# A change to a kernel

A Trainium2 kernel in Tile for eight cores. Each change is traced through the code before it is run; then its result is given, and at the end why.

## The inputs

From the reference program:

~~~python
D_MODEL = 1024
BATCH = 1
SEQ = 1024
DEPTH = 1
CHUNK = 64
MEM_LEN = 256
CONV_DIM = D_MODEL
CONV_WIDTH = 3
SB_HEADS = 16
SB_HEAD_DIM = 64
SB_DIM = SB_HEADS * SB_HEAD_DIM
SB_BLOCK = 128
X_HEADS = 4
X_HEAD_DIM = 256
X_DIM = X_HEADS * X_HEAD_DIM
N_BRANCH = 3
D_FF = 4 * D_MODEL
EPS = 1e-6
IN_SPLITS = [CONV_DIM, CONV_DIM, CONV_DIM, SB_DIM, SB_DIM, SB_DIM, X_DIM, N_BRANCH * D_MODEL]
IN_COLS = int(sum(IN_SPLITS))
kernel_name = "hybrid_conv_stickbreaking_memxattn_block"
_drawn_inputs = setup_float32
def setup_float32(seed: int = 0) -> dict:
    key = jax.random.key(0)
    ks = jax.random.split(key, 20)
    f32 = jnp.float32
    def nrm(k, shape, fan_in):
        return jax.random.normal(k, shape, f32) * (fan_in ** -0.5)
    def gain(k, shape):
        return 1.0 + 0.02 * jax.random.normal(k, shape, f32)
    L = DEPTH
    return {
        "x": jax.random.normal(ks[0], (BATCH, SEQ, D_MODEL), f32),
        "mem": jax.random.normal(ks[1], (BATCH, MEM_LEN, D_MODEL), f32),
        "g_mix": gain(ks[2], (L, D_MODEL)),
        "g_mem": gain(ks[3], (L, D_MODEL)),
        "w_in": nrm(ks[4], (L, D_MODEL, IN_COLS), D_MODEL),
        "conv_w": nrm(ks[5], (L, CONV_WIDTH, CONV_DIM), CONV_WIDTH),
        "w_conv_out": nrm(ks[6], (L, CONV_DIM, D_MODEL), CONV_DIM),
        "w_sb_out": nrm(ks[7], (L, SB_DIM, D_MODEL), SB_DIM),
        "q_norm_g": gain(ks[8], (L, X_HEAD_DIM)),
        "k_norm_g": gain(ks[9], (L, X_HEAD_DIM)),
        "w_mem_kv": nrm(ks[10], (L, D_MODEL, 2 * X_DIM), D_MODEL),
        "w_x_out": nrm(ks[11], (L, X_DIM, D_MODEL), X_DIM),
        "w_out": nrm(ks[12], (L, D_MODEL, D_MODEL), D_MODEL),
        "g_mlp": gain(ks[13], (L, D_MODEL)),
        "w_up": nrm(ks[14], (L, D_MODEL, D_FF), D_MODEL),
        "w_down": nrm(ks[15], (L, D_FF, D_MODEL), D_FF),
    }
def setup_float32(seed=0):
    import zlib
    import numpy as np
    out = dict(_drawn_inputs(seed))
    spreads = {}
    factors = {'g_mix': 2.896, 'g_mem': 8.0, 'q_norm_g': 8.0, 'k_norm_g': 8.0, 'g_mlp': 12.154}
    for name, (base, spread) in spreads.items():
        noise = np.random.default_rng([zlib.crc32(name.encode()), seed]).standard_normal(out[name].shape)
        drawn = base * np.exp(spread * noise) if base else spread * noise
        out[name] = __import__('jax').numpy.asarray(drawn.astype(out[name].dtype))
    for name, factor in factors.items():
        out[name] = (out[name] * factor).astype(out[name].dtype)
    return out
def setup_inputs():
    return {k: jnp.asarray(v).astype(jnp.bfloat16) for k, v in setup_float32(0).items()}
~~~

## The kernel

This version passes the check below.

~~~python
import concourse.bass as bass
import concourse.tile as tile
from concourse import mybir
from concourse.masks import make_identity
BF = mybir.dt.bfloat16
F16 = mybir.dt.float16
F32 = mybir.dt.float32
ACT = mybir.ActivationFunctionType
ALU = mybir.AluOpType
AX = mybir.AxisListType
GROUPS = [list(range(8))]
EPS = 1e-6
ZMAX = 44.0
NBIG = 15
NBIG2 = 3
FILL = [(1, 1), (1, 1), (2, 1), (2, 1), (1, 1), (1, 1)] + [(2, 1)] * 8
def input_shard_spec():
    eight = ("core_a", "core_b", "hbm")
    return {
        "w_mem_kv": (None, None, eight),
        "conv_w": (None, None, eight),
        "x": (None, eight, None),
    }
def kernel(tc, ins, outs):
    nc = tc.nc
    ENG = mybir.EngineType
    with tc.manual_schedule(engines={ENG.PE, ENG.Activation, ENG.DVE, ENG.Pool, ENG.SP}):
        _kernel(tc, nc, ins, outs)
def _kernel(tc, nc, ins, outs):
    x = ins["x"][0]
    mem = ins["mem"][0]
    w_in = ins["w_in"][0]
    out = outs[0][0]
    chain = []
    def after(d, first):
        tc.add_manual_dep(
            d.ins, first.ins.name,
            mybir.DependencyInfo(mybir.DependencyClass.Sync, mybir.DependencyReason.DATA),
            reason="pace the loads",
        )
    pace = [3]
    def load(depth=0, **dma):
        d = nc.sync.dma_start(**dma)
        depth = depth or pace[0]
        if len(chain) >= depth:
            after(d, chain[-depth])
        chain.append(d)
    with (
        tc.tile_pool(name="const", bufs=1) as const,
        tc.tile_pool(name="keep", bufs=1) as keep,
        tc.tile_pool(name="wbig", bufs=NBIG) as wbig,
    ):
        psum_cm = tc.tile_pool(name="psum", bufs=1, space=bass.MemoryType.PSUM)
        psum = psum_cm.__enter__()
        def ps(name, shape=(128, 512), dt=F32, tag="ps", bufs=3):
            return psum.tile(list(shape), dt, tag=tag, name=name, bufs=bufs)
        def slot(name, pool=wbig):
            return pool.tile([128, 4096], BF, tag="w", name=name)
        def whalf(t, src, h):
            src = src.rearrange("(k p) n -> p k n", p=128)
            v = t[:].rearrange("p (k n) -> p k n", k=4)
            for q in range(2):
                load(out=v[:, 2 * q : 2 * q + 2, :], in_=src[:, 4 * h + 2 * q : 4 * h + 2 * q + 2, :])
            return v
        def wdown(t, i, h):
            src = ins["w_down"][0][:, 256 * i : 256 * i + 256].rearrange("(k p) n -> p k n", p=128)
            v = t[:].rearrange("p (k n) -> p k n", k=16)
            for q in range(2):
                load(out=v[:, 8 * q : 8 * q + 8, :], in_=src[:, 16 * h + 8 * q : 16 * h + 8 * q + 8, :])
            return v
        kvall = slot("kvall")[:].rearrange("p (r f) -> p r f", r=8)
        wt = {}
        wt["w_x_out"] = [slot(f"w_x_out{h}") for h in range(2)]
        hT = [slot(f"hT{h}")[:].rearrange("p (r k t) -> p r k t", r=8, k=4) for h in range(2)]
        for nm in ("w_conv_out", "w_sb_out", "w_out"):
            wt[nm] = [slot(f"{nm}{h}") for h in range(2)]
        pa_cm = tc.tile_pool(name="pha", bufs=1)
        pa = pa_cm.__enter__()
        p0_cm = tc.tile_pool(name="p0", bufs=1)
        p0 = p0_cm.__enter__()
        warm = p0.tile([128, 512], BF, name="warm")
        nc.vector.memset(warm[:], 0.0)
        pwarm = ps("pwarm")
        def spin(n, cols=512):
            for _ in range(n):
                nc.tensor.matmul(pwarm[:, 0:cols], warm[:, 0:128], warm[:, 0:cols], start=True, stop=True)
        memt = [p0.tile([128, 1024], BF, name=f"memt{i}") for i in range(2)]
        nc.scalar.dma_start(out=memt[0][:], in_=mem[0:128, :])
        nc.scalar.preload_act_table_set("natural_log_exp_and_others")
        xown = p0.tile([128, 1024], BF, name="xown")
        load(out=xown[:], in_=x)
        vga = const.tile([16, 128], BF, name="vga")
        for i, nm in enumerate(("g_mix", "g_mem")):
            nc.sync.dma_start(out=vga[8 * i : 8 * i + 8, :], in_=ins[nm].rearrange("o (k p) -> (o k) p", p=128))
        load(out=memt[1][:], in_=mem[128:256, :])
        wkv = p0.tile([128, 8, 256], BF, name="wkv")
        load(out=wkv[:], in_=ins["w_mem_kv"][0].rearrange("(k p) n -> p k n", p=128))
        sp_id = nc.sync.partition_id()
        wg = {}
        def load_win(name, group, parts=1):
            t = pa.tile([128, 8, 128], BF, tag="win", name="w_" + name, bufs=7)
            n = 8 // parts
            for i in range(parts):
                load(
                    out=t[:, n * i : n * i + n],
                    in_=w_in[128 * n * i : 128 * n * i + 128 * n, bass.ds(sp_id * 128 + group * 1024, 128)].rearrange(
                        "(k p) n -> p k n", p=128
                    ),
                )
            wg[name] = t
        load_win("q", 3)
        load_win("k", 4, 2)
        k_loads = chain[-2:]
        load_win("v", 5)
        ident = const.tile([128, 128], BF, name="ident")
        make_identity(nc, ident[:])
        vec = const.tile([15, 128], BF, name="vec")
        epsc = const.tile([128, 1], F32, name="epsc")
        nc.vector.memset(epsc[:], EPS)
        onesb = const.tile([128, 1], BF, name="onesb")
        nc.vector.memset(onesb[:], 1.0)
        tri = const.tile([128, 128], F16, name="tri")
        ones = const.tile([128, 128], F16, name="ones")
        msk = const.tile([128, 128], F32, name="msk")
        nc.vector.memset(ones[:], -1.0)
        nc.vector.memset(msk[:], ZMAX)
        gmix = const.tile([128, 16], F32, name="gmix")
        vcol = const.tile([128, 15], F32, name="vcol")
        gqk = const.tile([128, 2], F32, name="gqk")
        def rstd_of(pool, ss, n, width, name):
            r = pool.tile([128, width], F32, tag="rstd", name=name, bufs=4)
            nc.scalar.activation(out=r[:], in_=ss, func=ACT.Ln, scale=1.0 / n, bias=epsc[:])
            nc.scalar.activation(out=r[:], in_=r[:], func=ACT.Exp, scale=-0.5)
            return r
        ox = keep.tile([128, 8, 128], BF, name="ox")
        xoT = keep.tile([128, 8, 128], BF, name="xoT")
        mg = keep.tile([128, 8, 128], F32, name="mg")
        names = ("h0", "h1", "kv", "q", "g2", "u", "g0", "g1", "s")
        recv = {n: keep.tile([128, 8, 128], BF, name="recv_" + n)[:] for n in names[3:]}
        recv["kv"] = kvall
        for h in range(2):
            recv[f"h{h}"] = hT[h].rearrange("p r k t -> p r (k t)")
        qT = pa.tile([128, 1024], BF, name="qT")
        kT = pa.tile([128, 1024], BF, name="kT")
        vt = pa.tile([128, 8, 128], BF, name="vt")
        pay = pa.tile([128, 512], BF, name="pay")
        cc_cm = tc.collective(
            replica_groups=GROUPS, shared_outs=[recv[n] for n in names], sems=len(names) + 1, stream="a"
        )
        cc = cc_cm.__enter__()
        nc.gpsimd.dma_start(out=vec[8:10, :], in_=ins["q_norm_g"].rearrange("o (k p) -> (o k) p", p=128))
        nc.gpsimd.dma_start(out=vec[10:12, :], in_=ins["k_norm_g"].rearrange("o (k p) -> (o k) p", p=128))
        nc.gpsimd.dma_start(out=vec[0:8, :], in_=ins["g_mlp"].rearrange("o (k p) -> (o k) p", p=128))
        nc.gpsimd.dma_start(out=vec[12:15, :], in_=ins["conv_w"][0])
        def exchange(n, src, **how):
            sem = cc.sems[names.index(n)]
            local = cc.sems[-1] if n in ("h0", "h1") else None
            inc = cc.remote_dma_broadcast_einops(recv[n], src, remote_sem=sem, local_sem=local, **how)
            cc.wait_inc(sem, inc, acquire=[recv[n]])
        def a2a(n, src):
            exchange(n, src[:], rearrange="R P S F -> S P R F")
        spin(12, 256)
        pga = ps("pga", (128, 16), BF)
        nc.tensor.transpose(pga[:], vga[:], ident[0:16, 0:16])
        def stats(src, ss):
            junk = p0.tile([128, 1024], BF, tag="junk", name="junk", bufs=1)
            nc.scalar.activation(out=junk[:], in_=src[:], func=ACT.Square, accum_out=ss)
        def transp(src, dst, g, ks=range(8), tag="z"):
            pt = ps("pt", (128, 8, 128), BF, tag=tag, bufs=2 if tag == "z" else 3)
            for i, k in enumerate(ks):
                nc.tensor.transpose(pt[:, i, :], src[:, k * 128 : k * 128 + 128], ident[:])
            n = len(ks)
            if g is None:
                nc.scalar.activation(out=dst, in_=pt[:, 0:n, :], func=ACT.Copy)
            else:
                return nc.vector.tensor_tensor(
                    out=dst, in0=pt[:, 0:n, :], in1=g.unsqueeze(2).to_broadcast([128, n, 128]), op=ALU.mult
                )
        memT = p0.tile([128, 8, 256], BF, name="memT")
        mss = p0.tile([128, 2], F32, name="mss")
        oss = p0.tile([128, 2], F32, name="oss")
        orst = p0.tile([128, 1], F32, name="orst")
        ajunk = p0.tile([128, 1024], BF, name="ajunk")
        cut = 640
        nc.scalar.activation(out=ajunk[:, 0:cut], in_=xown[:, 0:cut], func=ACT.Square, accum_out=oss[:, 0:1])
        nc.vector.scalar_tensor_tensor(
            out=ajunk[:, cut:1024], in0=xown[:, cut:1024], scalar=1.0, in1=xown[:, cut:1024],
            op0=ALU.mult, op1=ALU.mult, accum_out=oss[:, 1:2],
        )
        nc.vector.tensor_scalar(
            out=oss[:, 1:2], in0=oss[:, 1:2], scalar1=1.0 / 1024, scalar2=EPS, op0=ALU.mult, op1=ALU.add
        )
        nc.vector.tensor_copy(out=gmix[:], in_=pga[:])
        nc.scalar.activation(out=orst[:], in_=oss[:, 0:1], func=ACT.Ln, scale=1.0 / 1024, bias=oss[:, 1:2])
        nc.scalar.activation(out=orst[:], in_=orst[:], func=ACT.Exp, scale=-0.5)
        hn = [p0.tile([128, 512], BF, name=f"hn{h}") for h in range(2)]
        hown = p0.tile([128, 8, 128], BF, name="hown")
        spin(16, 64)
        for h in range(2):
            nc.vector.tensor_scalar(
                out=hn[h][:], in0=xown[:, 512 * h : 512 * h + 512], scalar1=orst[:], scalar2=None, op0=ALU.mult
            )
        for h in range(2):
            pt = ps("pt", (128, 4, 128), BF, tag="z", bufs=2)
            for k in range(4):
                nc.tensor.transpose(pt[:, k, :], hn[h][:, k * 128 : k * 128 + 128], ident[:])
            if h == 0:
                t = nc.vector.tensor_tensor(
                    out=hown[:, 0:4, :], in0=pt[:], in1=gmix[:, 0:4].unsqueeze(2).to_broadcast([128, 4, 128]),
                    op=ALU.mult,
                )
                after(k_loads[0], t)
                for i in range(2):
                    stats(memt[i], mss[:, i : i + 1])
            else:
                for k in range(4):
                    nc.scalar.activation(
                        out=hown[:, 4 + k, :], in_=pt[:, k, :], func=ACT.Copy, scale=gmix[:, 4 + k : 5 + k]
                    )
            exchange(
                f"h{h}", hown[:, 4 * h : 4 * h + 4, :].rearrange("p k t -> p (k t)"), repeat="R P F -> S P R F"
            )
        nc.gpsimd.affine_select(
            out=tri[:], in_=ones[:], compare_op=ALU.is_ge, fill=0.0, base=0,
            pattern=[[-1, 128]], channel_multiplier=1,
        )
        nc.gpsimd.affine_select(
            out=msk[:], in_=msk[:], compare_op=ALU.is_gt, fill=-30000.0, base=0,
            pattern=[[1, 128]], channel_multiplier=-1,
        )
        load_win("xq", 6)
        for nm, g in (("ch", 0), ("cb", 1), ("cc", 2), ("g2", 9), ("g0", 7)):
            load_win(nm, g)
        W = {}
        W["w_x_out"] = [whalf(wt["w_x_out"][h], ins["w_x_out"][0], h) for h in range(2)]
        load_win("g1", 8)
        for nm in ("w_conv_out", "w_sb_out", "w_out"):
            W[nm] = [whalf(wt[nm][h], ins[nm][0], h) for h in range(2)]
        def wup_half(i, h, pool=wbig):
            return whalf(slot(f"wup{i}_{h}", pool), ins["w_up"][0][:, i * 1024 : i * 1024 + 1024], h)
        pace[0] = 2
        wup = [[wup_half(i, h) for h in range(2)] for i in range(4)]
        wdn = [[wdown(slot("wdn0_0"), 0, 0)], [], [], []]
        for i in range(2):
            t = transp(memt[i], memT[:, :, i * 128 : i * 128 + 128], gmix[:, 8:16], tag="z" if i else "ps")
        after(k_loads[1], t)
        rm = rstd_of(p0, mss[:], 1024, 2, "rm")
        pk = ps("pk", (128, 2, 256))
        buf = p0.tile([128, 2, 512], BF, name="buf")
        kvf = p0.tile([128, 2, 256], F32, name="kvf")
        kss = p0.tile([128, 2], F32, name="kss")
        kj = p0.tile([128, 256], BF, name="kj")
        for i in range(2):
            for k in range(8):
                nc.tensor.matmul(
                    pk[:, i, :], memT[:, k, i * 128 : i * 128 + 128], wkv[:, k, :], start=(k == 0), stop=(k == 7)
                )
            if i == 0:
                transp(xown, xoT[:], None)
        pv = ps("pv", (128, 15), BF)
        nc.tensor.transpose(pv[:, 0:15], vec[:], ident[0:15, 0:15])
        nc.vector.tensor_copy(out=vcol[:], in_=pv[:, 0:15])
        nc.vector.scalar_tensor_tensor(
            out=gqk[:], in0=vcol[:, 8:10], scalar=1.0 / 16.0, in1=vcol[:, 10:12], op0=ALU.mult, op1=ALU.mult
        )
        for i in range(2):
            nc.vector.tensor_scalar(
                out=kvf[:, i, :], in0=pk[:, i, :], scalar1=rm[:, i : i + 1], scalar2=None, op0=ALU.mult
            )
            nc.scalar.activation(out=kj[:], in_=kvf[:, i, :], func=ACT.Square, accum_out=kss[:, i : i + 1])
        nc.gpsimd.tensor_copy(out=buf[:, 1, :], in_=kvf[:].rearrange("p a b -> p (a b)"))
        rk = rstd_of(p0, kss[:], 256, 2, "rk")
        kn = p0.tile([128, 2, 256], BF, name="kn")
        for i in range(2):
            nc.vector.tensor_scalar(
                out=kn[:, i, :], in0=kvf[:, i, :], scalar1=rk[:, i : i + 1], scalar2=None, op0=ALU.mult
            )
        dv_id = nc.vector.partition_id()
        def kv_tail():
            pkt = ps("pkt", (128, 2, 256), BF)
            for i in range(2):
                for d in range(2):
                    nc.tensor.transpose(pkt[:, d, i * 128 : i * 128 + 128], kn[:, i, d * 128 : d * 128 + 128], ident[:])
            for d in range(2):
                nc.vector.tensor_scalar(
                    out=buf[:, 0, d * 256 : d * 256 + 256], in0=pkt[:, d, :], scalar1=gqk[:, d : d + 1],
                    scalar2=None, op0=ALU.mult,
                )
            nc.vector.tensor_copy(
                out=pay[:], in_=buf[:].rearrange("p a b -> p (a b)")[:, bass.ds((dv_id // 4) * 512, 512)]
            )
            cc.wait_inc(
                cc.sems[-1], 2 * nc.gpsimd.remote_dma_broadcast_local_sem_inc, acquire_for_writing=[hown[:]],
                block_collective=True,
            )
            exchange("kv", pay[:], repeat="R P F -> S P R F")
        def proj(name, j, done, p=None):
            p = ps("p_" + name)[:] if p is None else p
            def part(a):
                for k in range(4):
                    nc.tensor.matmul(
                        p.rearrange("p (r t) -> p r t", r=4), wg[name][:, 4 * a + k, :],
                        hT[a][:, 4 * j : 4 * j + 4, k, :], start=(a + k == 0), stop=(a + k == 4),
                    )
            part(0)
            yield
            part(1)
            done(p)
            yield
        pq = ps("p_q", (128, 2, 512), tag="z", bufs=2)
        def q_proj(j):
            def q_done(p):
                if j == 1:
                    nc.scalar.activation(out=qT[:, 0:512], in_=pq[:, 0, :], func=ACT.Copy, scale=0.125)
                    nc.vector.tensor_scalar(
                        out=qT[:, 512:1024], in0=pq[:, 1, :], scalar1=0.125, scalar2=None, op0=ALU.mult
                    )
            yield from proj("q", j, q_done, pq[:, j, :])
        def k_proj(j):
            def k_done(p):
                nc.vector.tensor_copy(out=kT[:, j * 512 : j * 512 + 512], in_=p[:])
            yield from proj("k", j, k_done)
        def v_proj(j):
            move = (lambda o, i: nc.scalar.activation(out=o, in_=i, func=ACT.Copy)) if j == 0 else (
                lambda o, i: nc.vector.tensor_copy(out=o, in_=i))
            p = ps("p_v", (128, 4, 128))
            for i in range(4):
                tt = 4 * j + i
                for k in range(8):
                    nc.tensor.matmul(
                        p[:, i, :], hT[k // 4][:, tt, k % 4, :], wg["v"][:, k, :], start=(k == 0), stop=(k == 7)
                    )
                if i % 2:
                    if i == 3:
                        move(vt[:, 4 * j : 4 * j + 4, :], p[:])
                    yield
        def run(g, n=10**6):
            for _ in range(n):
                if next(g, 0) == 0:
                    return
        Q = [q_proj(j) for j in range(2)]
        K = [k_proj(j) for j in range(2)]
        for g in Q + K:
            run(g, 1)
        for g in Q:
            run(g)
        kv_tail()
        for g in K:
            run(g)
        run(v_proj(0))
        p0_cm.__exit__(None, None, None)
        p1_cm = tc.tile_pool(name="p1", bufs=1, reuse_waits="tile")
        p1 = p1_cm.__enter__()
        def snd(name):
            return p1.tile([128, 8, 128], BF, tag="snd", name=name, bufs=4)
        def half(t, j):
            return t[:, 4 * j : 4 * j + 4, :].rearrange("p a b -> p (a b)")
        soon = []
        def later(*steps):
            soon.append(list(steps))
        def tick():
            for steps in list(soon):
                steps.pop(0)()
                if not steps:
                    soon.remove(steps)
        def xq_work():
            qxT = snd("qxT")
            for j in range(2):
                def done(p, j=j):
                    nc.vector.tensor_copy(out=half(qxT, j), in_=p[:])
                yield from proj("xq", j, done)
            a2a("q", qxT)
        def conv_work():
            cp = p1.tile([128, 1026], BF, name="cp")
            nc.gpsimd.memset(cp[:, 0:2], 0.0)
            uT = snd("uT")
            for j in range(2):
                lo = j * 512
                ch = p1.tile([128, 512], F32, tag="cv", name="ch", bufs=3)
                acc = p1.tile([128, 512], F32, tag="cv", name="acc", bufs=3)
                def h_done(p):
                    nc.vector.tensor_copy(out=ch[:], in_=p[:])
                def b_done(p):
                    nc.vector.tensor_copy(out=half(uT, j), in_=p[:])
                def c_done(p):
                    own = cp[:, lo + 2 : lo + 514]
                    nc.vector.tensor_tensor(out=own, in0=p[:], in1=ch[:], op=ALU.mult)
                    nc.gpsimd.tensor_scalar(
                        out=acc[:], in0=own, scalar1=vcol[:, 14:15], scalar2=None, op0=ALU.mult
                    )
                def taps(j=j, lo=lo, acc=acc):
                    for w in (1, 0):
                        nc.vector.scalar_tensor_tensor(
                            out=acc[:], in0=cp[:, lo + w : lo + w + 512], scalar=vcol[:, 12 + w : 13 + w], in1=acc[:],
                            op0=ALU.mult, op1=ALU.add,
                        )
                    nc.vector.tensor_tensor(out=half(uT, j), in0=half(uT, j), in1=acc[:], op=ALU.mult)
                yield from proj("ch", j, h_done)
                yield from proj("cb", j, b_done)
                yield from proj("cc", j, c_done)
                later(lambda: None, taps, *([lambda: a2a("u", uT)] if j else []))
        def cross_work():
            qx = recv["q"]
            qsq = p1.tile([128, 8, 128], BF, tag="a", name="qsq", bufs=3)
            nc.gpsimd.tensor_tensor(out=qsq[:], in0=qx, in1=qx, op=ALU.mult)
            yield
            yield
            pss = ps("pss", (128, 4))
            for h in range(4):
                for d in range(2):
                    nc.tensor.matmul(pss[:, h : h + 1], qsq[:, 2 * h + d, :], onesb[:], start=(d == 0), stop=(d == 1))
            rq = rstd_of(p1, pss[:], 256, 4, "rq")
            mx = p1.tile([128, 4], F32, name="mx")
            den = p1.tile([128, 4], F32, name="den")
            nm = p1.tile([128, 4], F32, name="nm")
            pr = p1.tile([128, 4, 256], BF, name="pr")
            for hh in range(2):
                h2s = slice(2 * hh, 2 * hh + 2)
                p = ps("psc", (128, 2, 256))
                for i in range(2):
                    h = 2 * hh + i
                    for d in range(2):
                        nc.tensor.matmul(
                            p[:, i, :], qx[:, 2 * h + d, :], kvall[:, h, d * 256 : d * 256 + 256],
                            start=(d == 0), stop=(d == 1),
                        )
                nc.vector.tensor_reduce(out=mx[:, h2s], in_=p[:], axis=AX.X, op=ALU.max)
                nc.vector.scalar_tensor_tensor(
                    out=nm[:, h2s], in0=mx[:, h2s], scalar=-1.0, in1=rq[:, h2s], op0=ALU.mult, op1=ALU.mult
                )
                yield
                for i in range(2):
                    h = 2 * hh + i
                    nc.scalar.activation(
                        out=pr[:, h, :], in_=p[:, i, :], func=ACT.Exp, bias=nm[:, h : h + 1], scale=rq[:, h : h + 1],
                        accum_out=den[:, h : h + 1],
                    )
                yield
                yield
            rden = p1.tile([128, 4], F32, name="rden")
            nc.vector.reciprocal(out=rden[:], in_=den[:])
            for h in range(4):
                nc.gpsimd.tensor_scalar(
                    out=pr[:, h, :], in0=pr[:, h, :], scalar1=rden[:, h : h + 1], scalar2=None, op0=ALU.mult
                )
            yield
            yield
            yield
            ppt = ps("ppt", (128, 8, 128), BF)
            for h in range(4):
                for m in range(2):
                    nc.tensor.transpose(ppt[:, 2 * h + m, :], pr[:, h, m * 128 : m * 128 + 128], ident[:])
            prT = p1.tile([128, 8, 128], BF, name="prT")
            nc.vector.tensor_copy(out=prT[:], in_=ppt[:])
            yield
            yield
            for hf in range(2):
                p = ps("pox", (128, 4, 128))
                for c in range(4):
                    h, d = 2 * hf + c // 2, c % 2
                    for m in range(2):
                        nc.tensor.matmul(
                            p[:, c, :], kvall[:, 4 + h, m * 256 + d * 128 : m * 256 + d * 128 + 128],
                            prT[:, 2 * h + m, :], start=(m == 0), stop=(m == 1),
                        )
                nc.vector.tensor_copy(out=ox[:, 4 * hf : 4 * hf + 4, :], in_=p[:])
                yield
        def gate_work(n):
            gT = snd("gT" + n)
            for j in range(2):
                def done(p, j=j):
                    t = p1.tile([128, 512], F32, tag="cv", name="gf", bufs=3)
                    nc.vector.tensor_scalar(out=t[:], in0=p[:], scalar1=-ZMAX, scalar2=None, op0=ALU.max)
                    steps = [
                        lambda: nc.scalar.activation(out=t[:], in_=t[:], func=ACT.Exp, scale=-1.0),
                        lambda: nc.scalar.activation(out=t[:], in_=t[:], func=ACT.Ln, bias=1.0),
                        lambda: nc.scalar.activation(out=half(gT, j), in_=t[:], func=ACT.Exp, scale=-1.0),
                    ]
                    later(*steps, *([lambda: a2a(n, gT)] if j else []))
                yield from proj(n, j, done)
        def mm_T(w, rhs, tile, hf, ks, cs=range(4)):
            for c in cs:
                col = (4 * hf + c) * 128
                for k in ks:
                    nc.tensor.matmul(
                        tile[:, c, :], w[k // 4][:, k % 4, col : col + 128], rhs[:, k, :],
                        start=(k == 0 and c == 0), stop=(k == 7), skip_group_check=True,
                    )
        def branch(i, bank, pool):
            w, rhs, g = (("w_x_out", ox, "g2"), ("w_conv_out", recv["u"], "g0"), ("w_sb_out", recv["s"], "g1"))[i]
            for hf in range(2):
                p = bank("py")
                for c in (0, 2):
                    mm_T(W[w], rhs, p, hf, range(8), range(c, c + 2))
                    if c == 0:
                        yield
                hs = slice(4 * hf, 4 * hf + 4)
                if i == 0:
                    nc.vector.tensor_tensor(out=mg[:, hs, :], in0=p[:], in1=recv[g][:, hs, :], op=ALU.mult)
                else:
                    t = pool.tile([128, 4, 128], F32, tag="cv", name="mt", bufs=3)
                    nc.vector.tensor_tensor(out=t[:], in0=p[:], in1=recv[g][:, hs, :], op=ALU.mult)
                    nc.vector.tensor_tensor(
                        out=(mg if i == 1 else mgb)[:, hs, :], in0=t[:], in1=mg[:, hs, :], op=ALU.add
                    )
                yield
        def ps_bank(name):
            return ps(name, (128, 4, 128))
        oT = snd("oT")
        units = [(0, b) for b in (3, 2, 1, 0)] + [(1, b) for b in range(7, -1, -1)]
        st = {}
        acc_s = {0: None, 1: None}
        po = {}
        def s1(n):
            j, b = units[n]
            c0 = max(0, 128 * b - 512 * j)
            z = ps("z", (128, 2, 512), tag="z", bufs=2)
            for h in range(2):
                nc.tensor.matmul(
                    z[:, h, c0:512], kT[64 * h : 64 * h + 64, b * 128 : b * 128 + 128],
                    qT[64 * h : 64 * h + 64, j * 512 + c0 : j * 512 + 512],
                    start=True, stop=False, skip_group_check=True,
                )
            cc0 = c0
            if 128 * b >= 512 * j:
                zd = z[:, :, c0 : c0 + 128]
                nc.vector.tensor_tensor(
                    out=zd, in0=zd, in1=msk[:].unsqueeze(1).to_broadcast([128, 2, 128]), op=ALU.min
                )
                cc0 = c0 + 128
            if cc0 < 512:
                zr = z[:, :, cc0:512]
                nc.vector.tensor_scalar(out=zr, in0=zr, scalar1=ZMAX, scalar2=None, op0=ALU.min)
            e = p1.tile([128, 2, 512], F32, tag="e", name="e", bufs=1)
            nc.scalar.activation(out=e[:, :, c0:512], in_=z[:, :, c0:512], func=ACT.Exp)
            st[n] = (z, e, c0)
        def s1b(n):
            z, e, c0 = st[n]
            s = p1.tile([128, 2, 512], F16, tag="s", name="s", bufs=3)
            nc.scalar.activation(out=s[:, :, c0:512], in_=e[:, :, c0:512], func=ACT.Ln, bias=1.0)
            st[n] = (z, s, c0)
        def s2(n):
            j, b = units[n]
            z, s, c0 = st[n]
            prev = acc_s[j]
            for h in range(2):
                nc.tensor.matmul(
                    z[:, h, c0:512], tri[:], s[:, h, c0:512], start=False, stop=prev is None, skip_group_check=True
                )
            if prev is not None:
                old, o0 = prev
                for h in range(2):
                    nc.tensor.matmul(
                        z[:, h, o0:512], ones[:], old[:, h, o0:512], start=False, stop=True, skip_group_check=True
                    )
            if b > 0:
                if prev is None:
                    acc_s[j] = (s, c0)
                else:
                    new = p1.tile([128, 2, 512], F16, tag="sps", name="sps", bufs=2)
                    nc.vector.tensor_tensor(
                        out=new[:, :, o0:512], in0=old[:, :, o0:512], in1=s[:, :, o0:512], op=ALU.add
                    )
                    if c0 < o0:
                        nc.vector.tensor_copy(out=new[:, :, c0:o0], in_=s[:, :, c0:o0])
                    acc_s[j] = (new, c0)
            a = p1.tile([128, 2, 512], BF, tag="a", name="a", bufs=3)
            nc.scalar.activation(out=a[:, :, c0:512], in_=z[:, :, c0:512], func=ACT.Exp)
            st[n] = (a, c0)
        def s3(n):
            j, b = units[n]
            a, c0 = st.pop(n)
            first = j not in po
            if first:
                po[j] = ps("po", tag="o", bufs=1)
            for h in range(2):
                nc.tensor.matmul(
                    po[j][64 * h : 64 * h + 64, c0:512], vt[:, b, 64 * h : 64 * h + 64], a[:, h, c0:512],
                    start=first, stop=b == 0, skip_group_check=True,
                )
            if b == 0:
                nc.scalar.activation(out=half(oT, j), in_=po[j][:], func=ACT.Copy)
        def fillers():
            yield from v_proj(1)
            yield from xq_work()
            C = conv_work()
            X = cross_work()
            for i in range(6):
                if i == 3:
                    next(X)
                next(C)
                yield
            def rest():
                yield from C
                yield from gate_work("g2")
                yield from gate_work("g0")
                yield from gate_work("g1")
            R = rest()
            while next(X, 0) is None:
                next(R, 0)
                yield
            yield from branch(0, ps_bank, p1)
            yield from R
        def ticking(g):
            for _ in g:
                tick()
                yield
        F = ticking(fillers())
        N = len(units)
        for n in range(N + 2):
            if n < N:
                s1(n)
            run(F, FILL[n][0])
            if 1 <= n <= N:
                s2(n - 1)
            if n < N:
                s1b(n)
            run(F, FILL[n][1])
            if n >= 2:
                s3(n - 2)
        a2a("s", oT)
        run(F)
        run(ticking(branch(1, ps_bank, p1)))
        cc_cm.__exit__(None, None, None)
        p1_cm.__exit__(None, None, None)
        pa_cm.__exit__(None, None, None)
        psum_cm.__exit__(None, None, None)
        psum_cm = tc.tile_pool(name="psumb", bufs=1, space=bass.MemoryType.PSUM, reuse_waits="tile")
        psum = psum_cm.__enter__()
        with (
            tc.tile_pool(name="phb", bufs=1, reuse_waits="tile") as pb,
            tc.tile_pool(name="wbig2", bufs=NBIG2, reuse_waits="tile") as wbig2,
        ):
            pace[0] = 3
            order = [(0, 1), (1, 0), (1, 1), (2, 0), (2, 1), (3, 0), (3, 1)]
            for n, (i, h) in enumerate(order):
                wdn[i].append(wdown(slot(f"wdn{i}_{h}", wbig2 if n < NBIG2 else wbig), i, h))
            def bank(name):
                return ps(name, (128, 4, 128), tag="b", bufs=6)
            mgb = pb.tile([128, 8, 128], BF, name="mgb")
            run(branch(2, bank, pb))
            x2 = pb.tile([128, 8, 128], BF, name="x2")
            h2 = pb.tile([128, 8, 128], BF, name="h2")
            xsq = pb.tile([128, 8, 128], BF, name="xsq")
            xg = pb.tile([128, 8, 128], BF, name="xg")
            nc.vector.tensor_tensor(
                out=xg[:], in0=xoT[:], in1=vcol[:, 0:8].unsqueeze(2).to_broadcast([128, 8, 128]), op=ALU.mult
            )
            late = []
            def x2_done(p, hf):
                for c in range(4):
                    k = 4 * hf + c
                    nc.vector.scalar_tensor_tensor(
                        out=h2[:, k, :], in0=p[:, c, :], scalar=vcol[:, k : k + 1], in1=xg[:, k, :],
                        op0=ALU.mult, op1=ALU.add,
                    )
                late.append((p, hf))
            px = [bank("px0"), bank("px1")]
            for hf in range(2):
                mm_T(W["w_out"], mgb, px[hf], hf, range(4))
            for hf in range(2):
                mm_T(W["w_out"], mgb, px[hf], hf, range(4, 8))
                x2_done(px[hf], hf)
            for p, hf in late:
                hs = slice(4 * hf, 4 * hf + 4)
                nc.vector.tensor_tensor(out=x2[:, hs, :], in0=p[:], in1=xoT[:, hs, :], op=ALU.add)
            nc.gpsimd.tensor_tensor(out=xsq[:], in0=x2[:], in1=x2[:], op=ALU.mult)
            aT = pb.tile([128, 32, 128], BF, name="aT")
            def up_done(i):
                def done(p, hf):
                    r = pb.tile([128, 4, 128], F32, tag="relu", name="relu", bufs=2)
                    nc.scalar.activation(out=r[:], in_=p[:], func=ACT.Relu)
                    nc.vector.tensor_tensor(
                        out=aT[:, 8 * i + 4 * hf : 8 * i + 4 * hf + 4, :], in0=r[:], in1=p[:], op=ALU.mult
                    )
                return done
            pu = [bank("pu0"), bank("pu1")]
            for hf in range(2):
                mm_T(wup[0], h2, pu[hf], hf, range(4))
            for hf in range(2):
                mm_T(wup[0], h2, pu[hf], hf, range(4, 8))
                up_done(0)(pu[hf], hf)
            for i in range(1, 4):
                for hf in range(2):
                    p = bank("pu")
                    mm_T(wup[i], h2, p, hf, range(8))
                    up_done(i)(p, hf)
            pms = ps("pms", (128, 1), tag="t", bufs=2)
            for k in range(8):
                nc.tensor.matmul(pms[:], xsq[:, k, :], onesb[:], start=(k == 0), stop=(k == 7))
            r2 = pb.tile([128, 1], F32, name="r2")
            nc.vector.tensor_scalar(out=r2[:], in0=pms[:], scalar1=1.0 / 1024, scalar2=EPS, op0=ALU.mult, op1=ALU.add)
            m2 = pb.tile([128, 1], F32, name="m2")
            nc.vector.tensor_copy(out=m2[:], in_=r2[:])
            nc.vector.reciprocal(out=r2[:], in_=r2[:])
            x2t = pb.tile([128, 1024], BF, name="x2t")
            pxt = ps("px2t", (128, 8, 128), BF, tag="t", bufs=2)
            for k in range(8):
                nc.tensor.transpose(pxt[:, k, :], x2[:, k, :], ident[:])
            nc.vector.tensor_copy(out=x2t[:], in_=pxt[:].rearrange("p a b -> p (a b)"))
            x2s = pb.tile([128, 256], BF, name="x2s")
            nc.vector.tensor_scalar(out=x2s[:], in0=x2t[:, 768:1024], scalar1=m2[:], scalar2=None, op0=ALU.mult)
            ev = [slot(f"every{c}") for c in range(2)]
            every = [t[:].rearrange("p (c r f) -> p c r f", c=2, r=8) for t in ev]
            with tc.collective(replica_groups=GROUPS, shared_outs=[t[:] for t in ev], sems=10, stream="b") as oc:
                out_r = out.rearrange("(r p) f -> p r f", p=128)
                def send(c, g, mine, ts, part):
                    dst = every[g // 2][ts, g % 2, :, part]
                    inc = oc.remote_dma_broadcast_einops(
                        dst, mine, remote_sem=oc.sems[c], local_sem=oc.sems[9], repeat="R P F -> S P R F"
                    )
                    oc.wait_inc(oc.sems[c], inc, acquire=[dst])
                def store(eng, g, ts):
                    eng.dma_start(out=out_r[ts, :, 256 * g : 256 * g + 256], in_=every[g // 2][ts, g % 2])
                for c in range(2):
                    cs = slice(128 * c, 128 * c + 128)
                    p = ps("pdn", (128, 128), tag="b", bufs=6)
                    for k in range(32):
                        nc.tensor.matmul(
                            p[:], aT[:, k, :], wdn[0][k // 16][:, k % 16, cs], start=(k == 0), stop=(k == 31)
                        )
                    mine = pb.tile([128, 128], BF, tag=f"mine{c}", name="mine", bufs=1)
                    nc.vector.scalar_tensor_tensor(
                        out=mine[:], in0=p[:], scalar=r2[:], in1=x2t[:, cs], op0=ALU.mult, op1=ALU.add
                    )
                    send(c, 0, mine[:], slice(0, 128), cs)
                ready = 0, slice(0, 128)
                pieces = [(128 * (c % 2) // 2, 256 * (c // 2), 128) for c in range(2, 7)] + [(64, 768, 64), (64, 896, 64)]
                for c, (t0, c0, n) in enumerate(pieces, 2):
                    g, ts, part = c0 // 256, slice(t0, t0 + 64), slice(c0 % 256, c0 % 256 + 2 * n)
                    scaled = {6: 0, 8: 1}.get(c)
                    p = [ps("pdn", (128, n), tag="b", bufs=6)[64 * i : 64 * i + 64, :] for i in range(2)]
                    for k in range(32):
                        for i in range(2):
                            w0 = part.start + n * i
                            nc.tensor.matmul(
                                p[i], aT[:, k, ts], wdn[g][k // 16][:, k % 16, w0 : w0 + n],
                                start=(k == 0), stop=(k == 31 and i != scaled), skip_group_check=True,
                            )
                            if k == 31 and i == scaled:
                                nc.tensor.matmul(
                                    p[i], ident[:, ts], x2s[:, w0 : w0 + n],
                                    start=False, stop=True, skip_group_check=True,
                                )
                    mine = pb.tile([128, 2 * n], BF, tag=f"mine{c}", name="mine", bufs=1)
                    for i in range(2):
                        cs = slice(n * i, n * i + n)
                        if i == scaled:
                            nc.scalar.activation(out=mine[ts, cs], in_=p[i], func=ACT.Copy, scale=r2[ts])
                        else:
                            nc.vector.scalar_tensor_tensor(
                                out=mine[ts, cs], in0=p[i], scalar=r2[ts], in1=x2t[ts, c0 + n * i : c0 + n * i + n],
                                op0=ALU.mult, op1=ALU.add,
                            )
                    send(c, g, mine[ts], ts, part)
                    if ready != (g, ts):
                        store(nc.scalar if c < 7 else nc.sync, *ready)
                    ready = g, ts
                store(nc.sync, *ready)
                oc.wait_inc(
                    oc.sems[9], 9 * nc.gpsimd.remote_dma_broadcast_local_sem_inc, block_collective=True,
                )
        psum_cm.__exit__(None, None, None)
~~~

## The check

Each version is built for the chip and then run in the instruction-level simulator with its race detector on. The run must end, and the outputs must be finite and agree with the reference within bounds. A version can fail by a data race, a semaphore race, a deadlock, NaN or inf, wrong values, a read of memory that it has not written, or a refusal by the build. The simulator fills memory that was never written with NaN and refuses most reads of bytes that still belong to an earlier tile. Tile gives a tile its slot at its first write; tiles of one tag take their slots in the order in which the code first writes them, while other ready work may be reordered; a deadlock over slots is found when the kernel is built.

## Change 1, to the kernel above

~~~diff
--- before.py
+++ after.py
@@ -13,7 +13,7 @@
 ZMAX = 44.0
 NBIG = 15
 NBIG2 = 3
-FILL = [(1, 1), (1, 1), (2, 1), (2, 1), (1, 1), (1, 1)] + [(2, 1)] * 8
+FILL = [(1, 1), (1, 1), (2, 1), (1, 0), (1, 1), (1, 1)] + [(2, 1)] * 8
 def input_shard_spec():
     eight = ("core_a", "core_b", "hbm")
     return {
@@ -356,6 +356,7 @@
         def half(t, j):
             return t[:, 4 * j : 4 * j + 4, :].rearrange("p a b -> p (a b)")
         soon = []
+        gates = []
         def later(*steps):
             soon.append(list(steps))
         def tick():
@@ -363,6 +364,8 @@
                 steps.pop(0)()
                 if not steps:
                     soon.remove(steps)
+            if gates:
+                gates.pop(0)()
         def xq_work():
             qxT = snd("qxT")
             for j in range(2):
@@ -476,7 +479,9 @@
                         lambda: nc.scalar.activation(out=t[:], in_=t[:], func=ACT.Ln, bias=1.0),
                         lambda: nc.scalar.activation(out=half(gT, j), in_=t[:], func=ACT.Exp, scale=-1.0),
                     ]
-                    later(*steps, *([lambda: a2a(n, gT)] if j else []))
+                    gates.extend(steps)
+                    if j:
+                        gates.append(lambda: a2a(n, gT))
                 yield from proj(n, j, done)
         def mm_T(w, rhs, tile, hf, ks, cs=range(4)):
             for c in cs:
~~~

### Trace

1. Hunks in order.
 - `FILL` entry 3 goes from `(2, 1)` to `(1, 0)`: two fewer filler steps at n=3.
 - `gates = []` is a new host-side list beside `soon`.
 - `tick()` now also pops and runs at most one entry of `gates`.
 - In `gate_work`, `later(*steps, a2a)` becomes `gates.extend(steps)` plus, for j=1, `gates.append(lambda: a2a(n, gT))`. This touches tag "cv" (3 slots), tag "snd" (4 slots), `recv["g2"]`, `recv["g0"]`, `recv["g1"]` and their semaphores.

2. FILL. Does the shorter row starve a unit of data? Cumulative steps are 2, 4, 7, 8, 10, 12, 15, then +3 per trip, giving 36 by n=13. `v_proj(1)` yields twice, so `vt[:, 4:8]` is issued within n=0, and the first b≥4 unit is n=4, whose `s3` comes at n=6. `run(g, 0)` does nothing. The shift closes.

3. Filler length. `v_proj(1)` gives 2 steps, `xq_work` 4, the C loop 6. `cross_work` has one yield consumed at i==3, then 1 + 6 + 3 + 2 + 2 = 14 left. The `while` therefore takes 14 trips, each with one step of `rest()`. `branch(0)` gives 4 (two per `hf`), and the rest of R follows. Since C has 12 yields and 6 are spent, R trips 1–6 are C, 7–10 are g2, 11–14 are g0. Branch 0 is ticks 15–18 and g1 is 19–22. The total is 12 + 22 = 34, below 36, so F is exhausted inside the loop and `run(F)` adds no tick: on exhaustion the `for` ends without `tick()`.

4. Closures. Do the delayed lambdas see the right `t`, `j`, `gT`, `n`? `done(p, j=j)` makes `t` and `j` local per call, and `gT`, `n` belong to one `gate_work` frame. Each lambda keeps its own tile. Closed by `def done(p, j=j):`.

5. The gate queue by hand. A `done` falls on the second step of each `proj`, and the tick follows in the same step.
 - 8: push g2.0 (3), run Exp; 9: Ln; 10: push g2.1 (3 + a2a), run g2.0's last Exp.
 - 11: g2.1 Exp; 12: push g0.0, run g2.1 Ln; 13: g2.1 Exp; 14: push g0.1 + a2a, run `a2a("g2")`.
 - 15, 16, 17: g0.0; 18, 19: g0.1 Exp, Ln; 20: push g1.0, run g0.1 last Exp; 21: `a2a("g0")`.
 - 22: push g1.1 (3 + a2a), run g1.0 Exp. Left in the list: g1.0 two, g1.1 three, one a2a, six entries.

6. Are g2 and g0 sent before their readers are issued? `branch(0)` first reads `recv["g2"]` in step 16, after tick 14. `branch(1)` reads `recv["g0"]` from step 24, after tick 21. Both close.

7. Tag "cv". Can a fourth tile wait on a step that is issued after it? g1.1's write at 22 reuses the slot of g0.0, finished at 17. In `branch(1)`, `mt` for hf 0 at 24 follows g0.1's last step at 20, and `mt` for hf 1 at 26 follows g1.0's last step at 24. No cycle arises.

8. Do the six leftovers drain? The only ticking afterwards is `run(ticking(branch(1, ps_bank, p1)))`, with four yields: ticks 23–26. They run g1.0 Ln, g1.0 Exp, g1.1 Exp, g1.1 Ln. Two entries remain: g1.1's last Exp, which would write `half(gT, 1)`, and `a2a("g1", gT)`. Next comes `cc_cm.__exit__(None, None, None)`. The later `run(branch(2, bank, pb))` is not wrapped in `ticking`, so nothing pops `gates` again. Under the old `later`, g1.1 alone would take ticks 22, 23, 24 and the a2a 25, which fits.

9. Who writes `recv["g1"]` then? It is a `keep` tile `recv_g1`; the only writer is the broadcast in `exchange`, under `a2a(n, gT)`. Every core runs the same program, so no peer sends it either, and the matching `cc.wait_inc` is also absent, so nothing hangs on that semaphore.

10. The reader stays: `branch(2)` takes `("w_sb_out", recv["s"], "g1")` and issues `in1=recv[g][:, hs, :]` into `t`, then `mgb`. That reads 128×8×128 bf16 never written. Whether the collective's `shared_outs` alone gives the tile a slot lies outside the printed lines; in either case the bytes have no writer.

11. Weighing. The read of unwritten `recv_g1` is certain on every schedule, because it comes from host-side counting. NaN through `mgb` into the outputs would be only its consequence. No earlier hang, race or slot fault was found. The forecast is a refused read of unwritten memory at the first gate multiply of `branch(2)`.

Verdict before the run: it reads memory that it has not written, or goes out of bounds (chance of passing: 3 in 100).

### Result

The version read memory that it had not written, or went out of bounds.

~~~text
concourse.bass_interp.WorkerFailure: Worker process crashed during simulation: 1 (exit code 1), 2 (exit code 1), 3 (exit code 1), 4 (exit code 1), 5 (exit code 1), 6 (exit code 1), 7 (exit code 1), 8 (exit code 1)
Worker 1 raised RuntimeError: Attempt to read data for sbuf tensor recv_g1_174 (id: 43) accessed memory that's uninitialized
(The other workers' errors are in this exception's `raised`, and on stderr.)
~~~

## Trying a fix

Steps 8 to 10 already found this fault: the message's `recv_g1_174` is the `recv["g1"]` that step 9 leaves without a writer. A repair must run the last Exp and `a2a("g1", gT)` before `branch(2)` reads `recv["g1"]`; draining `gates` after `branch(1)` keeps the one-per-tick pacing and the `FILL` row.

~~~diff
--- before.py
+++ after.py
@@ -627,4 +627,6 @@
         run(F)
         run(ticking(branch(1, ps_bank, p1)))
+        while gates:
+            tick()
         cc_cm.__exit__(None, None, None)
         p1_cm.__exit__(None, None, None)
~~~

The loop pops the two remaining entries in order, so `gT` is complete before its broadcast and `recv_g1` gets its announced count while the collective and `p1` are still open. No tile or slot is added; g1 still follows the send of s. By then both `mt` tiles have been written, so no cv slot waits on the drain. The remaining risk is a race from the shifted `FILL` order that the crash hid. Chance of passing: 91 in 100.

The patched version passed the check.

The pass confirms that running the two leftover entries before the collective closes gives `recv["g1"]` its writer; the patched version was not run on a chip. The patch cures the fault and keeps the new `FILL` row and the one-entry-per-tick queue. In program order g1's last Exp and its send now come after all of `branch(1)`'s steps. Draining between `run(F)` and `branch(1)` is another place.

## Why change 1 failed

A step put off in a host-side list becomes part of the program only when a tick pops it. The new queue serves one entry per tick, and six gate halves of three steps plus three sends make 21 entries against 19 pops, at ticks 8 to 26. In the passing kernel `later` kept one list per half and `tick` advanced every list, so g1's send came at tick 25. A chip would be harmed: by the code no instruction fills those bytes, so the third gate would be leftover data.

The trace in hindsight. The forecast was right. Step 8 decided it, and steps 9 and 10, which found no other writer and a reader that remains, also hold. Recounting gives the same figures: 34 filler steps against 36 asked and 14 `while` trips. Step 10 left open whether `shared_outs` alone gives the tile a slot; the message's "uninitialized" settles that the tile was there, unwritten. The trace named no second fault, and the patched version, which passed with the drain as its only addition, showed none.

To carry over. When deferred trace-time steps move from parallel lists to one queue popped once per tick, count entries against the pops that come before the collective and the pools close, or drain the queue there, and check that every send whose receive buffer is read later gets popped.
